# A change to a kernel

A Trainium2 kernel in Tile for eight cores. Each change is traced through the code before it is run; then its result is given, and at the end why.

## The inputs

From the reference program:

~~~python
D_MODEL = 1024
BATCH = 1
SEQ = 512
DEPTH = 2
N_MIXERS = 2
DN_HEADS = 8
DN_HEAD_DIM = 128
DN_INNER = DN_HEADS * DN_HEAD_DIM
DN_CONV = 4
DN_CHUNK = 64
DN_IN_COLS = 4 * DN_INNER + 2 * DN_HEADS
CV_WIDTH = 31
MEM_LEN = 256
XA_HEADS = 4
XA_HEAD_DIM = D_MODEL // XA_HEADS
D_FF = 4 * D_MODEL
N_DN_LAYERS = (DEPTH + 1) // 2
N_CV_LAYERS = DEPTH // 2
RMS_EPS = 1e-6
LN_EPS = 1e-5
kernel_name = "hybrid_deltanet_conformer_xattn_trunk"
~~~

## The kernel

This version passes the check below. Parts that the changes do not touch are left out, as marked.

~~~python
from concourse import bass, mybir
F16 = mybir.dt.float16
BF = mybir.dt.bfloat16
F32 = mybir.dt.float32
AF = mybir.ActivationFunctionType
OP = mybir.AluOpType
AX = mybir.AxisListType
GROUPS = [list(range(8))]
C8 = ("core_a", "core_b", "hbm")
P = 128
def input_shard_spec():
    return {
        "dn_a_log": (None, C8),
        "dn_dt_bias": (None, C8),
        "dn_w_out": (None, None, C8),
        "cv_norm": (None, C8),
        "cv_w_dw": (None, None, C8),
        "cv_b_dw": (None, C8),
        "cv_ln_g": (None, C8),
        "cv_ln_b": (None, C8),
        "cv_w_pw2": (None, None, C8),
        "cv_b_pw2": (None, C8),
# ... lines 23 to 28 left out
def kernel(tc, ins, outs):
    nc = tc.nc
    out = outs[0]
    V, G, T = nc.vector, nc.gpsimd, nc.tensor
    class Act:
        def __init__(self):
            self.load, self.seen = None, []
        def _dep(self, a, b):
            tc.add_manual_dep(a.ins, b.ins.name, mybir.DependencyInfo(mybir.DependencyClass.NoSync, mybir.DependencyReason.DATA), reason="table order")
        def preload(self, name):
            i = nc.scalar.preload_act_table_set(name)
            for s in self.seen:
                self._dep(i, s)
            self.load, self.seen = i, []
        def activation(self, *a, **k):
            i = nc.scalar.activation(*a, **k)
            if a[2] in (AF.Ln, AF.Exp, AF.Silu, AF.Tanh):
                self._dep(i, self.load)
                self.seen.append(i)
            return i
        def copy(self, *a, **k):
            return nc.scalar.copy(*a, **k)
    A = Act()
# ... lines 52 to 56 left out
    with es:
        W = es.enter_context(tc.sbuf_pool(name="W", bufs=1))
        PP = es.enter_context(tc.psum_pool(name="PP", bufs=8))
        ds = contextlib.ExitStack()
        D = ds.enter_context(tc.sbuf_pool(name="D", bufs=1))
        def ps(shape=(P, 512), dt=F32):
            return PP.tile(list(shape), dt, name="ps")
        def bc(ap, n):
            return ap.unsqueeze(1).broadcast_to([ap.shape[0], n, ap.shape[1]])
        def kp(ap):
            return ap.rearrange("(k p) f -> p k f", p=P)
        def w(shape, dt, name):
            return W.tile(shape, dt, name=name)
        def d(shape, dt, name):
            return D.tile(shape, dt, name=name)
        dma = nc.sync.dma_start
# ... lines 73 to 79 left out
        def row(eng, which, name, ap, n):
            c = cnt[which]
            rp[name] = (which, c)
            eng.dma_start(out=(rows, rows2)[which][c:c + n, :], in_=ap)
            cnt[which] += n
        def r128(ap):
            return ap.rearrange("l (k p) -> (l k) p", p=P)
# ... lines 87 to 89 left out
        def load_in(j):
            dma(out=win[:, j], in_=kp(w_in[:, bass.ds(pid * P + 1024 * j, P)]))
# ... lines 92 to 105 left out
        dma(out=sc2[:, 0:1], in_=ins["dn_dt_bias"][0:1, 0:1].broadcast_to([P, 1]))
        dma(out=sc2[:, 1:2], in_=ins["dn_a_log"][0:1, 0:1].broadcast_to([P, 1]))
        memr = d([P, 2, 1024], BF, "memr")
        dma(out=memr[:], in_=ins["mem"][0].rearrange("(t p) f -> p t f", p=P))
        S_ = nc.sync
# ... lines 111 to 114 left out
        dma(out=xc[:], in_=ins["x"][0, :, bass.ds(pid * P, P)].rearrange("(t p) f -> p t f", p=P))
# ... lines 116 to 125 left out
        wkv, wq, wo, wup, wdn = [], [], [], [], []
        def load_xa(l):
            a = w([P, 2, 8, 256], BF, f"wkv{l}")
            for j in range(2):
                dma(out=a[:, j], in_=kp(ins["xa_w_kv"][l][:, bass.ds(head * 256 + 1024 * j, 256)]))
            b = w([P, 8, 256], BF, f"wq{l}")
            dma(out=b[:], in_=kp(ins["xa_w_q"][l][:, bass.ds(head * 256, 256)]))
            wkv.append(a)
            wq.append(b)
        def load_o(l):
            c = w([P, 8, P], BF, f"wo{l}")
            dma(out=c[:], in_=kp(ins["xa_w_o"][l]))
            wo.append(c)
        def load_mlp(l):
            a = w([P, 8, 512], BF, f"wup{l}")
            dma(out=a[:], in_=kp(ins["mlp_w_up"][l]))
            b = w([P, 4, 1024], BF, f"wdn{l}")
            dma(out=b[:], in_=kp(ins["mlp_w_down"][l]))
            wup.append(a)
            wdn.append(b)
        load_xa(0)
        wout = w([P, 8, P], BF, "wout")
        dma(out=wout[:], in_=kp(ins["dn_w_out"][0]))
        load_o(0)
        load_mlp(0)
        load_xa(1)
        ms.__exit__(None, None, None)
        def blockdiag(tile, b):
            G.memset(tile[:], 1.0)
            n = P // b
            t3 = tile[:].rearrange("p (n b) -> p n b", b=b)
            G.affine_select(out=t3, in_=t3, pattern=[[-b, n], [0, b]], compare_op=OP.is_ge, fill=0.0, base=0, channel_multiplier=1)
            G.affine_select(out=t3, in_=t3, pattern=[[b, n], [0, b]], compare_op=OP.is_ge, fill=0.0, base=b - 1, channel_multiplier=-1)
        idb = w([P, P], BF, "idb")
        G.memset(idb[:], 1.0)
        G.affine_select(out=idb[:], in_=idb[:], pattern=[[-1, P]], compare_op=OP.is_equal, fill=0.0, base=0, channel_multiplier=1)
        id16 = w([P, P], F16, "id16")
        V.tensor_copy(out=id16[:], in_=idb[:])
        idf = w([P, P], F32, "idf")
        V.tensor_copy(out=idf[:], in_=idb[:])
        onesb = w([P, P], BF, "onesb")
        V.memset(onesb[:], 1.0)
        onesf = w([P, P], F32, "onesf")
        V.memset(onesf[:], 1.0)
        cst = w([P, 4], F32, "cst")
        V.memset(cst[:, 0:1], 1e-6)
        V.memset(cst[:, 1:2], 1e-5)
        V.memset(cst[:, 2:3], -1.0)
        V.memset(cst[:, 3:4], -0.5 * 4.852030263919617)
        e6, e5, neg1, qsc = cst[:, 0:1], cst[:, 1:2], cst[:, 2:3], cst[:, 3:4]
        madd = d([P, P], F32, "madd")
        G.memset(madd[:], 0.0)
        G.affine_select(out=madd[:], in_=madd[:], pattern=[[1, P]], compare_op=OP.is_ge, fill=-1e30, base=0, channel_multiplier=-1)
        su = d([P, P], F16, "su")
        G.memset(su[:], 1.0)
        G.affine_select(out=su[:], in_=su[:], pattern=[[1, P]], compare_op=OP.is_gt, fill=0.0, base=0, channel_multiplier=-1)
        triu = d([P, P], F32, "triu")
        G.memset(triu[:], 1.0)
        G.affine_select(out=triu[:], in_=triu[:], pattern=[[1, P]], compare_op=OP.is_ge, fill=0.0, base=0, channel_multiplier=-1)
        lvl = {}
        prev = id16
        for b in (2, 4, 8, 16, 32, 64, 128):
            if b < 128:
                bd = d([P, P], F16, f"bd{b}")
                blockdiag(bd, b)
            else:
                bd = d([P, P], F16, "bd128")
                G.memset(bd[:], 1.0)
            m = d([P, P], F16, f"lv{b}")
            G.tensor_tensor(out=m[:], in0=bd[:], in1=prev[:], op=OP.subtract)
            lvl[b // 2] = m
            prev = bd
        par = w([P, 2], F32, "par")
        parsel = w([P, 4], F32, "parsel")
        V.memset(parsel[:, 0:1], 1.0)
        V.memset(parsel[:, 1:2], 0.0)
        V.memset(parsel[:, 2:3], 1.0)
        vpid = nc.vector.partition_id()
        vpar = vpid % 2
        V.tensor_copy(out=par[:], in_=parsel[:, bass.ds(vpar, 2)])
        prms = []
        for i, rw_ in enumerate((rows, rows2)):
# ... lines 208 to 211 left out
            prms.append(prm)
        def col(name, i=0, n=1):
            which, c = rp[name]
            return prms[which][:, c + i:c + i + n]
        scf = w([P, 2], F32, "scf")
        V.tensor_copy(out=scf[:], in_=sc2[:])
        def sl(t):
            return slice(t * P, (t + 1) * P)
        hres = w([P, 512], F32, "hres")
# ... lines 221 to 247 left out
        ddiag = w([P, 31, P], BF, "ddiag")
        def proj(j):
            pj = ps()
            for k in range(8):
                T.matmul(pj[:], lhsT=win[:, j, k, :], rhs=xh[:, k, :], start=(k == 0), stop=(k == 7))
            return pj
# ... lines 254 to 264 left out
        pc = conv4(1, pk_)
        k_ = d([P, 512], F32, "k_")
        A.activation(k_[:], pc[:], AF.Silu)
        pc = conv4(0, pq_)
# ... lines 269 to 276 left out
        V.tensor_tensor(out=ab[:], in0=pab[:], in1=rxc[:].unsqueeze(2).broadcast_to([P, 4, 2]), op=OP.mult)
# ... lines 278 to 286 left out
        V.tensor_scalar(out=sp2[:], in0=ab[:, :, 1], scalar1=scf[:, 0:1], scalar2=0.0, op0=OP.add, op1=OP.max)
        V.tensor_tensor(out=sp[:], in0=sp[:], in1=sp2[:], op=OP.add)
        g_ = d([P, 4], F32, "g_")
        V.tensor_scalar(out=g_[:], in0=sp[:], scalar1=nal[:], scalar2=-1.0, op0=OP.mult, op1=OP.mult)
        V.tensor_scalar(out=beta[:], in0=beta[:], scalar1=1.0, scalar2=None, op0=OP.add)
        V.reciprocal(out=beta[:], in_=beta[:])
# ... lines 293 to 301 left out
        V.tensor_scalar(out=ncol[:], in0=pgc[:], scalar1=-1.0, scalar2=None, op0=OP.mult)
        E_ = d([P, 512], F32, "E_")
        V.tensor_tensor(out=E_[:].rearrange("p (t f) -> p t f", f=P), in0=pgb[:].rearrange("p (t f) -> p t f", f=P), in1=bc(madd[:], 4), op=OP.add)
# ... lines 305 to 309 left out
        V.tensor_tensor(out=dTs[:], in0=pbb[:], in1=dTs[:], op=OP.mult)
        def l2(src, nm, bias):
            sq = d([P, 512], BF, f"sq{nm}")
            V.tensor_tensor(out=sq[:], in0=src[:], in1=src[:], op=OP.mult)
# ... lines 314 to 328 left out
        U = d([P, 512], F16, "U")
        V.tensor_tensor(out=U[:], in0=pU[:], in1=dTs[:], op=OP.mult)
# ... lines 331 to 336 left out
        def four(nm):
            return [[d([P, P], F16, f"{nm}{i}_{t}") for t in range(4)] for i in range(2)]
# ... lines 339 to 402 left out
        KA, VM = {}, {}
# ... lines 404 to 426 left out
        def memside(l, tp, kp_):
            if l == 0:
                yield from memprep()
            mn = tp.tile([P, 8, 256], F16, name=f"mn{l}")
            for k in range(8):
                G.tensor_scalar(out=mn[:, k, :], in0=mm["memT"][:, k, :], scalar1=col("memg", 8 * l + k), scalar2=1.0, op0=OP.mult, op1=OP.mult)
            wqT = tp.tile([P, 2, 1024], BF, name=f"wqT{l}")
            for j in range(2):
                p = ps((P, 1024), BF)
                for k in range(8):
                    T.transpose(p[:, sl(k)], wq[l][:, k, sl(j)], idb[:])
                for i in range(2):
                    (V.tensor_copy if i else A.copy)(wqT[:, j, i * 512:(i + 1) * 512], p[:, i * 512:(i + 1) * 512])
                yield
            KT = tp.tile([P, 2, 256], F16, name=f"KT{l}")
            for j in range(2):
                p = ps((P, 256))
                for k in range(8):
                    T.matmul(p[:], lhsT=wkv[l][:, 0, k, sl(j)], rhs=mn[:, k, :], start=(k == 0), stop=(k == 7))
                V.tensor_tensor(out=KT[:, j, :], in0=p[:], in1=mm["rmb"][:], op=OP.mult)
                yield
            Vm = kp_.tile([P, 2, 256], F16, name=f"Vm{l}")
            Am = kp_.tile([P, 8, 256], F16, name=f"Am{l}")
            KA[l], VM[l] = Am, Vm
            for m in range(2):
                p = ps((P, 256))
                for k in range(8):
                    T.matmul(p[:], lhsT=mn[:, k, sl(m)], rhs=wkv[l][:, 1, k, :], start=(k == 0), stop=(k == 7))
                A.activation(Vm[:, m, :], p[:], AF.Copy, scale=mm["rmc"][:, m:m + 1])
                yield
            for k in range(8):
                p = ps((P, 256))
                for j in range(2):
                    T.matmul(p[:], lhsT=wqT[:, j, sl(k)], rhs=KT[:, j, :], start=(j == 0), stop=(j == 1))
                if k % 2:
                    V.tensor_scalar(out=Am[:, k, :], in0=p[:], scalar1=col("xag", 8 * l + k), scalar2=None, op0=OP.mult)
                else:
                    A.activation(Am[:, k, :], p[:], AF.Copy, scale=col("xag", 8 * l + k))
                if k % 2:
                    yield
        fill = side()
        def filler(n=1):
            for _ in range(n):
                next(fill, None)
# ... lines 471 to 497 left out
        payA = []
        for t in range(4):
# ... lines 500 to 511 left out
            if t < 3:
# ... lines 513 to 519 left out
                else:
                    gl = egc[:, t * P + 127:t * P + 128]
                    V.scalar_tensor_tensor(out=S16n[:], in0=Sf[:], scalar=gl, in1=pS[:], op0=OP.mult, op1=OP.add)
                    V.scalar_tensor_tensor(out=Sn[:], in0=Sf[:], scalar=gl, in1=pS[:], op0=OP.mult, op1=OP.add)
                S16, Sf = S16n, Sn
            filler(2)
            if t % 2 == 1:
                hs = slice((t // 2) * 256, (t // 2) * 256 + 256)
                osq = d([P, 256], BF, f"osq{t}")
                A.activation(osq[:], po[:], AF.Square)
                pq = ps((P, 256))
                T.matmul(pq[:], lhsT=onesb[:], rhs=osq[:], start=True, stop=True)
                ro = d([P, 256], F32, f"ro{t}")
                A.activation(ro[:], pq[:], AF.Ln, bias=e6, scale=1.0 / 128)
                A.activation(ro[:], ro[:], AF.Exp, scale=-0.5)
                V.tensor_tensor(out=ro[:], in0=ro[:], in1=zs[:, hs], op=OP.mult)
                og = w([P, 256], F16, f"og{t}")
                V.scalar_tensor_tensor(out=og[:], in0=po[:], scalar=col("dno"), in1=ro[:], op0=OP.mult, op1=OP.mult)
                payA.append(og)
        filler(100)
        ds.close()
        L = es.enter_context(tc.sbuf_pool(name="L", bufs=1, reuse_waits="tile"))
        R = es.enter_context(tc.sbuf_pool(name="R", bufs=2, reuse_waits="tile"))
        R1 = es.enter_context(tc.sbuf_pool(name="R1", bufs=1, reuse_waits="tile"))
        def w(shape, dt, name):
            return L.tile(shape, dt, name=name)
        pw1 = w([P, 2, 8, P], BF, "pw1")
        for j in range(2):
            dma(out=pw1[:, j], in_=kp(ins["cv_w_pw1"][0][:, bass.ds(pid * P + 1024 * j, P)]))
        pw2 = w([P, 8, P], BF, "pw2")
        dma(out=pw2[:], in_=kp(ins["cv_w_pw2"][0]))
        load_o(1)
        load_mlp(1)
        upad = w([P, 32 + 512], F16, "upad")
        V.memset(upad[:, 0:32], 0.0)
        def exchange(h, parts):
            with tc.collective(replica_groups=GROUPS, shared_outs=[p[0] for p in parts], sems=len(parts), stream=f"s{h}") as cc:
                incs = []
                for i, (dst, src, kind, pat) in enumerate(parts):
                    incs.append(cc.remote_dma_broadcast_einops(dst, src, remote_sem=cc.sems[i], **{kind: pat}))
                for i, (dst, src, kind, pat) in enumerate(parts):
                    cc.wait_inc(cc.sems[i], incs[i], acquire=[dst])
        AGP = "R p f -> S p R f"
        ROWP = "R p f -> S (R p) f"
        HS = [slice(0, 256), slice(256, 512)]
        def gather(h, src):
            dst = R.tile([P, 8, 256], F16, name=f"hx{h}")
            exchange(h, [(dst[:], src, "repeat", AGP)])
            return dst
        def send_h(h, gain):
            hv = hres[:, HS[h]]
            pay = R.tile([P, 256], F16, name=f"pay{h}")
            if gain is None:
                V.tensor_copy(out=pay[:], in_=hv)
            else:
                V.tensor_scalar(out=pay[:], in0=hv, scalar1=gain, scalar2=None, op0=OP.mult)
            sq = R.tile([P, 256], BF, name=f"sqh{h}")
            A.activation(sq[:], hv, AF.Square)
            p = ps((1, 256))
            T.matmul(p[:], lhsT=onesb[:, 0:1], rhs=sq[:], start=True, stop=True)
            rw = R.tile([1, 256], F32, name=f"rw{h}")
            A.copy(rw[:], p[:])
            hx = R.tile([P, 8, 256], F16, name=f"hx{h}")
            rr = R.tile([8, 256], F32, name=f"rr{h}")
            exchange(h, [(hx[:], pay[:], "repeat", AGP), (rr[:], rw[:], "repeat", ROWP)])
            return hx, rr
        def rbc(h, rr):
            p = ps((P, 256))
            T.matmul(p[:], lhsT=onesf[0:8, :], rhs=rr[:], start=True, stop=True)
            r = R.tile([P, 256], F32, name=f"rb{h}")
            A.activation(r[:], p[:], AF.Ln, bias=e6, scale=1.0 / 1024)
            A.activation(r[:], r[:], AF.Exp, scale=-0.5)
            return r
        def proj_add(h, src, wt, pair=False, bias=None):
            p = ps((P, 256))
            for k in range(8):
                if pair:
                    rhs = src[:].rearrange("p r (j t) -> p r j t", j=2)[:, 2 * (k // 2):2 * (k // 2) + 2, k % 2, :]
                else:
                    rhs = src[:, k, :]
                T.matmul(p[:], lhsT=wt[:, k, :], rhs=rhs, start=(k == 0), stop=(k == 7))
            if bias is None:
                V.tensor_tensor(out=hres[:, HS[h]], in0=p[:], in1=hres[:, HS[h]], op=OP.add)
            else:
                V.scalar_tensor_tensor(out=hres[:, HS[h]], in0=p[:], scalar=bias, in1=hres[:, HS[h]], op0=OP.add, op1=OP.add)
        st = [None, None]
        for h in range(2):
            st[h] = gather(h, payA[h][:])
        for h in range(2):
            proj_add(h, st[h], wout)
            st[h] = send_h(h, None)
        def xattn(l):
            nxt = [None, None]
            for h in range(2):
                hx, rr = st[h]
                p2 = ps((P, 2))
                for t in range(2):
                    T.matmul(p2[:, t:t + 1], lhsT=rr[:, sl(t)], rhs=onesf[0:8, 0:1], start=True, stop=True)
                rc = R1.tile([P, 4], F32, name=f"rc{h}")
                V.tensor_tensor(out=rc[:, 0:2], in0=p2[:], in1=par[:], op=OP.mult)
                V.tensor_tensor(out=rc[:, 2:3], in0=rc[:, 0:1], in1=rc[:, 1:2], op=OP.add)
                A.activation(rc[:, 3:4], rc[:, 2:3], AF.Ln, bias=e6, scale=1.0 / 1024)
                A.activation(rc[:, 3:4], rc[:, 3:4], AF.Exp, scale=-0.5)
                rs = R1.tile([P, 4], F32, name=f"rs{h}")
                V.tensor_scalar(out=rs[:, 0:1], in0=rc[:, 3:4], scalar1=1.0 / 16, scalar2=None, op0=OP.mult)
                hsel = R1.tile([P, 8, P], F16, name=f"hsel{h}")
                V.tensor_copy(out=hsel[:], in_=hx[:, :, bass.ds(vpar * P, P)])
                p = ps((P, 256))
                for k in range(8):
                    T.matmul(p[:], lhsT=hsel[:, k, :], rhs=KA[l][:, k, :], start=(k == 0), stop=(k == 7))
                V.reduce_max(out=rs[:, 1:2], in_=p[:], axis=AX.X)
                V.tensor_scalar(out=rs[:, 2:3], in0=rs[:, 1:2], scalar1=rs[:, 0:1], scalar2=-1.0, op0=OP.mult, op1=OP.mult)
                pe = R1.tile([P, 256], F32, name=f"pe{h}")
                A.activation(pe[:], p[:], AF.Exp, scale=rs[:, 0:1], bias=rs[:, 2:3], accum_out=rs[:, 3:4])
                iv = R1.tile([P, 1], F32, name=f"iv{h}")
                V.reciprocal(out=iv[:], in_=rs[:, 3:4])
                pn = R1.tile([P, 256], F16, name=f"pn{h}")
                V.tensor_scalar(out=pn[:], in0=pe[:], scalar1=iv[:], scalar2=None, op0=OP.mult)
                ptr = ps((P, 256), F16)
                for m in range(2):
                    T.transpose(ptr[:, sl(m)], pn[:, sl(m)], id16[:])
                pT_ = R1.tile([P, 256], F16, name=f"pT{h}")
                V.tensor_copy(out=pT_[:], in_=ptr[:])
                po_ = ps((P, 256))
                for j in range(2):
                    for m in range(2):
                        T.matmul(po_[:, sl(j)], lhsT=VM[l][:, m, sl(j)], rhs=pT_[:, sl(m)], start=(m == 0), stop=(m == 1))
                po16 = R.tile([P, 256], F16, name=f"pay{h}")
                A.copy(po16[:], po_[:])
                nxt[h] = gather(h, po16[:])
            for h in range(2):
                proj_add(h, nxt[h], wo[l], pair=True)
                st[h] = send_h(h, col("mlpg", l))
        def mlp(l, gain, last=False):
            red = [None, None]
            for h in range(2):
                hx, rr = st[h]
                rb = rbc(h, rr)
                mid = R1.tile([P, 4, 256], F16, name=f"mid{h}")
                for m2 in range(2):
                    p = ps((P, 2, 256))
                    for mm in range(2):
                        m = 2 * m2 + mm
                        for k in range(8):
                            T.matmul(p[:, mm, :], lhsT=wup[l][:, k, sl(m)], rhs=hx[:, k, :], start=(k == 0), stop=(k == 7))
                    ur = R.tile([P, 2, 256], F32, name=f"ur{h}")
                    V.scalar_tensor_tensor(out=ur[:], in0=p[:], scalar=0.0, in1=bc(rb[:], 2), op0=OP.max, op1=OP.mult)
                    A.activation(mid[:, 2 * m2:2 * m2 + 2, :], ur[:], AF.Square)
                part = R1.tile([P, 8, 256], F16, name=f"part{h}")
                for f2 in range(4):
                    p = ps((P, 2, 256))
                    for ff in range(2):
                        f = 2 * f2 + ff
                        for k in range(4):
                            T.matmul(p[:, ff, :], lhsT=wdn[l][:, k, sl(f)], rhs=mid[:, k, :], start=(k == 0), stop=(k == 3))
                    if f2 % 2 == 0:
                        V.tensor_copy(out=part[:, 2 * f2:2 * f2 + 2, :], in_=p[:])
                    else:
                        A.copy(part[:, 2 * f2:2 * f2 + 2, :], p[:])
                dst = R.tile([P, 8, 256], F16, name=f"hx{h}")
                exchange(h, [(dst[:], part[:], "rearrange", "R p S f -> S p R f")])
                red[h] = dst
            for h in range(2):
                x8 = red[h]
                s4 = R1.tile([P, 4, 256], F16, name=f"s4{h}")
                V.tensor_tensor(out=s4[:], in0=x8[:, 0:4, :], in1=x8[:, 4:8, :], op=OP.add)
                s2 = R1.tile([P, 2, 256], F32, name=f"s2{h}")
                V.tensor_tensor(out=s2[:], in0=s4[:, 0:2, :], in1=s4[:, 2:4, :], op=OP.add)
                V.tensor_tensor(out=s2[:, 0, :], in0=s2[:, 0, :], in1=s2[:, 1, :], op=OP.add)
                V.tensor_tensor(out=hres[:, HS[h]], in0=s2[:, 0, :], in1=hres[:, HS[h]], op=OP.add)
                if not last:
                    st[h] = send_h(h, gain)
        def conv():
            res = [None, None]
            for h in range(2):
                hx, rr = st[h]
                rb = rbc(h, rr)
                p = ps((P, 2, 256))
                for j in (1, 0):
                    for k in range(8):
                        T.matmul(p[:, j, :], lhsT=pw1[:, j, k, :], rhs=hx[:, k, :], start=(k == 0), stop=(k == 7))
                tg = R1.tile([P, 2, 256], F32, name=f"tg{h}")
                V.tensor_tensor(out=tg[:], in0=p[:], in1=bc(rb[:], 2), op=OP.mult)
                sg = R1.tile([P, 256], F32, name=f"sg{h}")
                V.tensor_scalar(out=sg[:], in0=tg[:, 1, :], scalar1=col("b1g"), scalar2=-40.0, op0=OP.add, op1=OP.max)
                A.activation(sg[:], sg[:], AF.Exp, scale=-1.0)
                A.activation(sg[:], sg[:], AF.Ln, bias=1.0)
                A.activation(sg[:], sg[:], AF.Exp, scale=-1.0)
                V.scalar_tensor_tensor(out=upad[:, 32 + 256 * h:288 + 256 * h], in0=tg[:, 0, :], scalar=col("b1a"), in1=sg[:], op0=OP.add, op1=OP.mult)
                pc = ps((P, 256))
                for j in range(31):
                    T.matmul(pc[:], lhsT=ddiag[:, j, :], rhs=upad[:, 2 + j + 256 * h:258 + j + 256 * h], start=(j == 0), stop=(j == 30))
                cc_ = R1.tile([P, 512], F32, name=f"cc{h}")
                V.tensor_scalar(out=cc_[:, 0:256], in0=pc[:], scalar1=col("bdw"), scalar2=None, op0=OP.add)
                A.activation(cc_[:, 256:512], pc[:], AF.Square, bias=col("bdw"))
                pst = ps((1, 512))
                T.matmul(pst[:], lhsT=onesf[:, 0:1], rhs=cc_[:], start=True, stop=True)
                rw = R1.tile([1, 512], F32, name=f"rwl{h}")
                A.copy(rw[:], pst[:])
                rr2 = R1.tile([8, 512], F32, name=f"rrl{h}")
                exchange(h, [(rr2[:], rw[:], "repeat", ROWP)])
                res[h] = (cc_, rr2)
            for h in range(2):
                cc_, rr2 = res[h]
                p = ps()
                T.matmul(p[:], lhsT=onesf[0:8, :], rhs=rr2[:], start=True, stop=True)
                mu = R1.tile([P, 512], F32, name=f"mu{h}")
                V.tensor_scalar(out=mu[:], in0=p[:], scalar1=1.0 / 1024, scalar2=None, op0=OP.mult)
                va = R1.tile([P, 256], F32, name=f"va{h}")
                V.tensor_tensor(out=va[:], in0=mu[:, 0:256], in1=mu[:, 0:256], op=OP.mult)
                V.tensor_tensor(out=va[:], in0=mu[:, 256:512], in1=va[:], op=OP.subtract)
                V.tensor_scalar(out=va[:], in0=va[:], scalar1=0.0, scalar2=None, op0=OP.max)
                A.activation(va[:], va[:], AF.Ln, bias=e5)
                A.activation(va[:], va[:], AF.Exp, scale=-0.5)
                xc_ = R1.tile([P, 256], F32, name=f"xc{h}")
                V.tensor_tensor(out=xc_[:], in0=cc_[:, 0:256], in1=mu[:, 0:256], op=OP.subtract)
                V.tensor_tensor(out=xc_[:], in0=xc_[:], in1=va[:], op=OP.mult)
                V.tensor_scalar(out=xc_[:], in0=xc_[:], scalar1=col("lng"), scalar2=col("lnb"), op0=OP.mult, op1=OP.add)
                sg = R1.tile([P, 256], F32, name=f"sg{h}")
                V.tensor_scalar(out=sg[:], in0=xc_[:], scalar1=-40.0, scalar2=None, op0=OP.max)
                A.activation(sg[:], sg[:], AF.Exp, scale=-1.0)
                A.activation(sg[:], sg[:], AF.Ln, bias=1.0)
                A.activation(sg[:], sg[:], AF.Exp, scale=-1.0)
                y = R.tile([P, 256], F16, name=f"pay{h}")
                V.tensor_tensor(out=y[:], in0=xc_[:], in1=sg[:], op=OP.mult)
                res[h] = gather(h, y[:])
            for h in range(2):
                proj_add(h, res[h], pw2, bias=col("b2"))
                st[h] = send_h(h, None)
        xattn(0)
        mlp(0, col("cvg"))
        for _ in memside(1, L, L):
            pass
        conv()
        xattn(1)
        mlp(1, None, last=True)
        fin = [None, None]
        for h in range(2):
            sq = R.tile([P, 256], BF, name=f"sqh{h}")
            A.activation(sq[:], hres[:, HS[h]], AF.Square)
            p = ps((1, 256))
            T.matmul(p[:], lhsT=onesb[:, 0:1], rhs=sq[:], start=True, stop=True)
            rw = R.tile([1, 256], F32, name=f"rw{h}")
            A.copy(rw[:], p[:])
            rr = R.tile([8, 256], F32, name=f"rr{h}")
            exchange(h, [(rr[:], rw[:], "repeat", ROWP)])
            fin[h] = rr
        for h in range(2):
            rb = rbc(h, fin[h])
            y = R1.tile([P, 256], BF, name=f"yf{h}")
            V.scalar_tensor_tensor(out=y[:], in0=hres[:, HS[h]], scalar=col("fng"), in1=rb[:], op0=OP.mult, op1=OP.mult)
            p = ps((P, 256), BF)
            for t in range(2):
                T.transpose(p[:, sl(t)], y[:, sl(t)], idb[:])
            yt = R1.tile([P, 256], BF, name=f"yt{h}")
            V.tensor_copy(out=yt[:], in_=p[:])
            dst = R.tile([P, 8, 256], BF, name=f"hx{h}")
            exchange(h, [(dst[:], yt[:], "repeat", AGP)])
            for t in range(2):
                r0 = h * 256 + t * P
                dma(out=out[0, r0:r0 + P, :].rearrange("p (r f) -> p r f", f=P), in_=dst[:, :, sl(t)])
~~~

## The check

Each version is built for the chip and then run in the instruction-level simulator with its race detector on. The run must end, and the outputs must be finite and agree with the reference within bounds. A version can fail by a data race, a semaphore race, a deadlock, NaN or inf, wrong values, a read of memory that it has not written, or a refusal by the build. The simulator fills memory that was never written with NaN and refuses most reads of bytes that still belong to an earlier tile. Tile gives a tile its slot at its first write; tiles of one tag take their slots in the order in which the code first writes them, while other ready work may be reordered; a deadlock over slots is found when the kernel is built.

## Change 1, to the kernel above

~~~diff
--- before.py
+++ after.py
@@ -167,11 +167,13 @@
         V.memset(onesb[:], 1.0)
         onesf = w([P, P], F32, "onesf")
         V.memset(onesf[:], 1.0)
-        cst = w([P, 4], F32, "cst")
+        cst = w([P, 5], F32, "cst")
         V.memset(cst[:, 0:1], 1e-6)
         V.memset(cst[:, 1:2], 1e-5)
         V.memset(cst[:, 2:3], -1.0)
         V.memset(cst[:, 3:4], -0.5 * 4.852030263919617)
+        V.memset(cst[:, 4:5], -2.772588722239781)
+        ln16 = cst[:, 4:5]
         e6, e5, neg1, qsc = cst[:, 0:1], cst[:, 1:2], cst[:, 2:3], cst[:, 3:4]
         madd = d([P, P], F32, "madd")
         G.memset(madd[:], 0.0)
@@ -550,6 +552,8 @@
         dma(out=pw2[:], in_=kp(ins["cv_w_pw2"][0]))
         load_o(1)
         load_mlp(1)
+        fnb = w([P, P], BF, "fnb")
+        dma(out=fnb[:], in_=ins["final_norm"][:].unsqueeze(0).broadcast_to([P, P]))
         upad = w([P, 32 + 512], F16, "upad")
         V.memset(upad[:, 0:32], 0.0)
         def exchange(h, parts):
@@ -560,111 +564,114 @@
                 for i, (dst, src, kind, pat) in enumerate(parts):
                     cc.wait_inc(cc.sems[i], incs[i], acquire=[dst])
         AGP = "R p f -> S p R f"
+        A2AP = "R p S f -> S p R f"
         ROWP = "R p f -> S (R p) f"
         HS = [slice(0, 256), slice(256, 512)]
+        MM = 0.131
+        XCH = 3.0
         def gather(h, src):
             dst = R.tile([P, 8, 256], F16, name=f"hx{h}")
             exchange(h, [(dst[:], src, "repeat", AGP)])
             return dst
-        def send_h(h, gain):
+        def half(h):
             hv = hres[:, HS[h]]
-            pay = R.tile([P, 256], F16, name=f"pay{h}")
-            if gain is None:
-                V.tensor_copy(out=pay[:], in_=hv)
-            else:
-                V.tensor_scalar(out=pay[:], in0=hv, scalar1=gain, scalar2=None, op0=OP.mult)
-            sq = R.tile([P, 256], BF, name=f"sqh{h}")
-            A.activation(sq[:], hv, AF.Square)
-            p = ps((1, 256))
-            T.matmul(p[:], lhsT=onesb[:, 0:1], rhs=sq[:], start=True, stop=True)
-            rw = R.tile([1, 256], F32, name=f"rw{h}")
-            A.copy(rw[:], p[:])
-            hx = R.tile([P, 8, 256], F16, name=f"hx{h}")
-            rr = R.tile([8, 256], F32, name=f"rr{h}")
-            exchange(h, [(hx[:], pay[:], "repeat", AGP), (rr[:], rw[:], "repeat", ROWP)])
-            return hx, rr
-        def rbc(h, rr):
-            p = ps((P, 256))
-            T.matmul(p[:], lhsT=onesf[0:8, :], rhs=rr[:], start=True, stop=True)
-            r = R.tile([P, 256], F32, name=f"rb{h}")
-            A.activation(r[:], p[:], AF.Ln, bias=e6, scale=1.0 / 1024)
-            A.activation(r[:], r[:], AF.Exp, scale=-0.5)
-            return r
-        def proj_add(h, src, wt, pair=False, bias=None):
-            p = ps((P, 256))
-            for k in range(8):
-                if pair:
-                    rhs = src[:].rearrange("p r (j t) -> p r j t", j=2)[:, 2 * (k // 2):2 * (k // 2) + 2, k % 2, :]
-                else:
-                    rhs = src[:, k, :]
-                T.matmul(p[:], lhsT=wt[:, k, :], rhs=rhs, start=(k == 0), stop=(k == 7))
-            if bias is None:
-                V.tensor_tensor(out=hres[:, HS[h]], in0=p[:], in1=hres[:, HS[h]], op=OP.add)
-            else:
-                V.scalar_tensor_tensor(out=hres[:, HS[h]], in0=p[:], scalar=bias, in1=hres[:, HS[h]], op0=OP.add, op1=OP.add)
-        st = [None, None]
-        for h in range(2):
-            st[h] = gather(h, payA[h][:])
-        for h in range(2):
-            proj_add(h, st[h], wout)
-            st[h] = send_h(h, None)
-        def xattn(l):
-            nxt = [None, None]
-            for h in range(2):
-                hx, rr = st[h]
-                p2 = ps((P, 2))
-                for t in range(2):
-                    T.matmul(p2[:, t:t + 1], lhsT=rr[:, sl(t)], rhs=onesf[0:8, 0:1], start=True, stop=True)
-                rc = R1.tile([P, 4], F32, name=f"rc{h}")
-                V.tensor_tensor(out=rc[:, 0:2], in0=p2[:], in1=par[:], op=OP.mult)
-                V.tensor_tensor(out=rc[:, 2:3], in0=rc[:, 0:1], in1=rc[:, 1:2], op=OP.add)
-                A.activation(rc[:, 3:4], rc[:, 2:3], AF.Ln, bias=e6, scale=1.0 / 1024)
-                A.activation(rc[:, 3:4], rc[:, 3:4], AF.Exp, scale=-0.5)
-                rs = R1.tile([P, 4], F32, name=f"rs{h}")
-                V.tensor_scalar(out=rs[:, 0:1], in0=rc[:, 3:4], scalar1=1.0 / 16, scalar2=None, op0=OP.mult)
-                hsel = R1.tile([P, 8, P], F16, name=f"hsel{h}")
-                V.tensor_copy(out=hsel[:], in_=hx[:, :, bass.ds(vpar * P, P)])
+            def proj(src, wt, pair=False):
                 p = ps((P, 256))
                 for k in range(8):
-                    T.matmul(p[:], lhsT=hsel[:, k, :], rhs=KA[l][:, k, :], start=(k == 0), stop=(k == 7))
+                    if pair:
+                        rhs = src[:].rearrange("p r (j t) -> p r j t", j=2)[:, 2 * (k // 2):2 * (k // 2) + 2, k % 2, :]
+                    else:
+                        rhs = src[:, k, :]
+                    T.matmul(p[:], lhsT=wt[:, k, :], rhs=rhs, start=(k == 0), stop=(k == 7))
+                return p
+            def send(p, base, gain=None, scaled=None):
+                pay = R.tile([P, 256], F16, name=f"pay{h}")
+                if gain is None:
+                    V.tensor_tensor(out=pay[:], in0=p[:], in1=base, op=OP.add)
+                else:
+                    V.scalar_tensor_tensor(out=pay[:], in0=p[:], scalar=gain, in1=scaled, op0=OP.mult, op1=OP.add)
+                V.tensor_tensor(out=hv, in0=p[:], in1=base, op=OP.add)
+                sq = R.tile([P, 256], BF, name=f"sqh{h}")
+                A.activation(sq[:], hv, AF.Square)
+                yield 0, 1.1
+                pr = ps((1, 256))
+                T.matmul(pr[:], lhsT=onesb[:, 0:1], rhs=sq[:], start=True, stop=True)
+                rw = R.tile([1, 256], F32, name=f"rw{h}")
+                A.copy(rw[:], pr[:])
+                hx = R.tile([P, 8, 256], F16, name=f"hx{h}")
+                rr = R.tile([8, 256], F32, name=f"rr{h}")
+                exchange(h, [(hx[:], pay[:], "repeat", AGP), (rr[:], rw[:], "repeat", ROWP)])
+                st["hx"], st["rr"] = hx, rr
+                yield MM, 2.3
+            def rbc(rr):
+                p = ps((P, 256))
+                T.matmul(p[:], lhsT=onesf[0:8, :], rhs=rr[:], start=True, stop=True)
+                r = R.tile([P, 256], F32, name=f"rb{h}")
+                A.activation(r[:], p[:], AF.Ln, bias=e6, scale=1.0 / 1024)
+                A.activation(r[:], r[:], AF.Exp, scale=-0.5)
+                return r
+            def scaled_res(gain):
+                t = R1.tile([P, 256], F32, name=f"hg{h}")
+                V.tensor_scalar(out=t[:], in0=hv, scalar1=gain, scalar2=None, op0=OP.mult)
+                return t
+            def xattn(l):
+                hx, rr = st["hx"], st["rr"]
+                p = ps((P, 256))
+                for k in range(8):
+                    T.matmul(p[:], lhsT=hx[:, k, bass.ds(ppar * P, P)], rhs=KA[l][:, k, :], start=(k == 0), stop=(k == 7))
+                rsel = R1.tile([8, P], F32, name=f"rsel{h}")
+                V.tensor_copy(out=rsel[:], in_=rr[:, bass.ds(vpar * P, P)])
+                p2 = ps((P, 1))
+                T.matmul(p2[:], lhsT=rsel[:], rhs=onesf[0:8, 0:1], start=True, stop=True)
+                rs = R1.tile([P, 4], F32, name=f"rs{h}")
+                A.activation(rs[:, 0:1], p2[:], AF.Ln, bias=e6, scale=1.0 / 1024)
+                A.activation(rs[:, 0:1], rs[:, 0:1], AF.Exp, scale=-0.5, bias=ln16)
                 V.reduce_max(out=rs[:, 1:2], in_=p[:], axis=AX.X)
                 V.tensor_scalar(out=rs[:, 2:3], in0=rs[:, 1:2], scalar1=rs[:, 0:1], scalar2=-1.0, op0=OP.mult, op1=OP.mult)
-                pe = R1.tile([P, 256], F32, name=f"pe{h}")
+                pe = R1.tile([P, 256], F16, name=f"pe{h}")
                 A.activation(pe[:], p[:], AF.Exp, scale=rs[:, 0:1], bias=rs[:, 2:3], accum_out=rs[:, 3:4])
                 iv = R1.tile([P, 1], F32, name=f"iv{h}")
                 V.reciprocal(out=iv[:], in_=rs[:, 3:4])
-                pn = R1.tile([P, 256], F16, name=f"pn{h}")
-                V.tensor_scalar(out=pn[:], in0=pe[:], scalar1=iv[:], scalar2=None, op0=OP.mult)
-                ptr = ps((P, 256), F16)
+                dg = R1.tile([P, P], F16, name=f"dg{h}")
+                V.tensor_scalar(out=dg[:], in0=id16[:], scalar1=iv[:], scalar2=None, op0=OP.mult)
+                yield 8 * MM + 0.1, 2.2
+                ptr = ps((P, 256))
                 for m in range(2):
-                    T.transpose(ptr[:, sl(m)], pn[:, sl(m)], id16[:])
+                    T.matmul(ptr[:, sl(m)], lhsT=pe[:, sl(m)], rhs=dg[:], start=True, stop=True)
                 pT_ = R1.tile([P, 256], F16, name=f"pT{h}")
                 V.tensor_copy(out=pT_[:], in_=ptr[:])
+                hg = scaled_res(col("mlpg", l))
+                yield MM, 0.7
                 po_ = ps((P, 256))
                 for j in range(2):
                     for m in range(2):
                         T.matmul(po_[:, sl(j)], lhsT=VM[l][:, m, sl(j)], rhs=pT_[:, sl(m)], start=(m == 0), stop=(m == 1))
                 po16 = R.tile([P, 256], F16, name=f"pay{h}")
                 A.copy(po16[:], po_[:])
-                nxt[h] = gather(h, po16[:])
-            for h in range(2):
-                proj_add(h, nxt[h], wo[l], pair=True)
-                st[h] = send_h(h, col("mlpg", l))
-        def mlp(l, gain, last=False):
-            red = [None, None]
-            for h in range(2):
-                hx, rr = st[h]
-                rb = rbc(h, rr)
+                ao = gather(h, po16[:])
+                yield 2 * MM, XCH
+                p = proj(ao, wo[l], pair=True)
+                yield 8 * MM, 0.2
+                yield from send(p, hv, col("mlpg", l), hg[:])
+            def up(l):
+                hx, rr = st["hx"], st["rr"]
                 mid = R1.tile([P, 4, 256], F16, name=f"mid{h}")
+                rb = None
                 for m2 in range(2):
                     p = ps((P, 2, 256))
                     for mm in range(2):
                         m = 2 * m2 + mm
                         for k in range(8):
                             T.matmul(p[:, mm, :], lhsT=wup[l][:, k, sl(m)], rhs=hx[:, k, :], start=(k == 0), stop=(k == 7))
+                        if rb is None:
+                            rb = rbc(rr)
                     ur = R.tile([P, 2, 256], F32, name=f"ur{h}")
                     V.scalar_tensor_tensor(out=ur[:], in0=p[:], scalar=0.0, in1=bc(rb[:], 2), op0=OP.max, op1=OP.mult)
                     A.activation(mid[:, 2 * m2:2 * m2 + 2, :], ur[:], AF.Square)
+                    yield 16 * MM + 0.3, 0
+                return mid
+            def mlp(l, gain):
+                mid = yield from up(l)
                 part = R1.tile([P, 8, 256], F16, name=f"part{h}")
                 for f2 in range(4):
                     p = ps((P, 2, 256))
@@ -676,105 +683,148 @@
                         V.tensor_copy(out=part[:, 2 * f2:2 * f2 + 2, :], in_=p[:])
                     else:
                         A.copy(part[:, 2 * f2:2 * f2 + 2, :], p[:])
-                dst = R.tile([P, 8, 256], F16, name=f"hx{h}")
-                exchange(h, [(dst[:], part[:], "rearrange", "R p S f -> S p R f")])
-                red[h] = dst
-            for h in range(2):
-                x8 = red[h]
-                s4 = R1.tile([P, 4, 256], F16, name=f"s4{h}")
-                V.tensor_tensor(out=s4[:], in0=x8[:, 0:4, :], in1=x8[:, 4:8, :], op=OP.add)
-                s2 = R1.tile([P, 2, 256], F32, name=f"s2{h}")
-                V.tensor_tensor(out=s2[:], in0=s4[:, 0:2, :], in1=s4[:, 2:4, :], op=OP.add)
-                V.tensor_tensor(out=s2[:, 0, :], in0=s2[:, 0, :], in1=s2[:, 1, :], op=OP.add)
-                V.tensor_tensor(out=hres[:, HS[h]], in0=s2[:, 0, :], in1=hres[:, HS[h]], op=OP.add)
-                if not last:
-                    st[h] = send_h(h, gain)
-        def conv():
-            res = [None, None]
-            for h in range(2):
-                hx, rr = st[h]
-                rb = rbc(h, rr)
-                p = ps((P, 2, 256))
-                for j in (1, 0):
-                    for k in range(8):
-                        T.matmul(p[:, j, :], lhsT=pw1[:, j, k, :], rhs=hx[:, k, :], start=(k == 0), stop=(k == 7))
-                tg = R1.tile([P, 2, 256], F32, name=f"tg{h}")
-                V.tensor_tensor(out=tg[:], in0=p[:], in1=bc(rb[:], 2), op=OP.mult)
-                sg = R1.tile([P, 256], F32, name=f"sg{h}")
-                V.tensor_scalar(out=sg[:], in0=tg[:, 1, :], scalar1=col("b1g"), scalar2=-40.0, op0=OP.add, op1=OP.max)
+                    if f2 < 3:
+                        yield 8 * MM, 0
+                hg = scaled_res(gain)
+                x8 = R.tile([P, 8, 256], F16, name=f"hx{h}")
+                exchange(h, [(x8[:], part[:], "rearrange", A2AP)])
+                yield 8 * MM, XCH + 0.5
+                p = proj_sum(x8)
+                yield 8 * MM, 0.2
+                yield from send(p, hv, gain, hg[:])
+            def proj_sum(x8):
+                p = ps((P, 256))
+                for k in range(8):
+                    T.matmul(p[:], lhsT=id16[:], rhs=x8[:, k, :], start=(k == 0), stop=(k == 7))
+                return p
+            def sigm(sg):
                 A.activation(sg[:], sg[:], AF.Exp, scale=-1.0)
                 A.activation(sg[:], sg[:], AF.Ln, bias=1.0)
                 A.activation(sg[:], sg[:], AF.Exp, scale=-1.0)
-                V.scalar_tensor_tensor(out=upad[:, 32 + 256 * h:288 + 256 * h], in0=tg[:, 0, :], scalar=col("b1a"), in1=sg[:], op0=OP.add, op1=OP.mult)
+            def conv():
+                hx, rr = st["hx"], st["rr"]
+                pgt = ps((P, 256))
+                for k in range(8):
+                    T.matmul(pgt[:], lhsT=pw1[:, 1, k, :], rhs=hx[:, k, :], start=(k == 0), stop=(k == 7))
+                rb = rbc(rr)
+                sg = R1.tile([P, 256], F32, name=f"sg{h}")
+                V.tensor_tensor(out=sg[:], in0=pgt[:], in1=rb[:], op=OP.mult)
+                V.tensor_scalar(out=sg[:], in0=sg[:], scalar1=col("b1g"), scalar2=-40.0, op0=OP.add, op1=OP.max)
+                sigm(sg)
+                pa = ps((P, 256))
+                for k in range(8):
+                    T.matmul(pa[:], lhsT=pw1[:, 0, k, :], rhs=hx[:, k, :], start=(k == 0), stop=(k == 7))
+                ta = R1.tile([P, 256], F32, name=f"ta{h}")
+                V.tensor_tensor(out=ta[:], in0=pa[:], in1=rb[:], op=OP.mult)
+                V.scalar_tensor_tensor(out=upad[:, 32 + 256 * h:288 + 256 * h], in0=ta[:], scalar=col("b1a"), in1=sg[:], op0=OP.add, op1=OP.mult)
+                hb = R1.tile([P, 256], F32, name=f"hg{h}")
+                V.tensor_scalar(out=hb[:], in0=hv, scalar1=col("b2"), scalar2=None, op0=OP.add)
+                yield 16 * MM + 0.5, 2.2
                 pc = ps((P, 256))
                 for j in range(31):
                     T.matmul(pc[:], lhsT=ddiag[:, j, :], rhs=upad[:, 2 + j + 256 * h:258 + j + 256 * h], start=(j == 0), stop=(j == 30))
-                cc_ = R1.tile([P, 512], F32, name=f"cc{h}")
-                V.tensor_scalar(out=cc_[:, 0:256], in0=pc[:], scalar1=col("bdw"), scalar2=None, op0=OP.add)
-                A.activation(cc_[:, 256:512], pc[:], AF.Square, bias=col("bdw"))
+                c16 = R1.tile([P, 256], F16, name=f"c16{h}")
+                V.tensor_scalar(out=c16[:], in0=pc[:], scalar1=col("bdw"), scalar2=None, op0=OP.add)
+                csq = R1.tile([P, 256], BF, name=f"csq{h}")
+                A.activation(csq[:], pc[:], AF.Square, bias=col("bdw"))
+                yield 31 * MM, 0.7
                 pst = ps((1, 512))
-                T.matmul(pst[:], lhsT=onesf[:, 0:1], rhs=cc_[:], start=True, stop=True)
+                T.matmul(pst[:, 0:256], lhsT=onesb[:, 0:1], rhs=c16[:], start=True, stop=True)
+                T.matmul(pst[:, 256:512], lhsT=onesb[:, 0:1], rhs=csq[:], start=True, stop=True)
                 rw = R1.tile([1, 512], F32, name=f"rwl{h}")
                 A.copy(rw[:], pst[:])
                 rr2 = R1.tile([8, 512], F32, name=f"rrl{h}")
                 exchange(h, [(rr2[:], rw[:], "repeat", ROWP)])
-                res[h] = (cc_, rr2)
-            for h in range(2):
-                cc_, rr2 = res[h]
+                yield 2 * MM, 2.2
                 p = ps()
-                T.matmul(p[:], lhsT=onesf[0:8, :], rhs=rr2[:], start=True, stop=True)
-                mu = R1.tile([P, 512], F32, name=f"mu{h}")
-                V.tensor_scalar(out=mu[:], in0=p[:], scalar1=1.0 / 1024, scalar2=None, op0=OP.mult)
+                T.matmul(p[:], lhsT=onesk[0:8, :], rhs=rr2[:], start=True, stop=True)
                 va = R1.tile([P, 256], F32, name=f"va{h}")
-                V.tensor_tensor(out=va[:], in0=mu[:, 0:256], in1=mu[:, 0:256], op=OP.mult)
-                V.tensor_tensor(out=va[:], in0=mu[:, 256:512], in1=va[:], op=OP.subtract)
+                A.activation(va[:], p[:, 0:256], AF.Square)
+                mu = R1.tile([P, 256], F32, name=f"mu{h}")
+                V.tensor_scalar(out=mu[:], in0=p[:, 0:256], scalar1=col("bdw"), scalar2=None, op0=OP.subtract)
+                V.tensor_tensor(out=va[:], in0=p[:, 256:512], in1=va[:], op=OP.subtract)
                 V.tensor_scalar(out=va[:], in0=va[:], scalar1=0.0, scalar2=None, op0=OP.max)
                 A.activation(va[:], va[:], AF.Ln, bias=e5)
                 A.activation(va[:], va[:], AF.Exp, scale=-0.5)
                 xc_ = R1.tile([P, 256], F32, name=f"xc{h}")
-                V.tensor_tensor(out=xc_[:], in0=cc_[:, 0:256], in1=mu[:, 0:256], op=OP.subtract)
+                V.tensor_tensor(out=xc_[:], in0=pc[:], in1=mu[:], op=OP.subtract)
                 V.tensor_tensor(out=xc_[:], in0=xc_[:], in1=va[:], op=OP.mult)
                 V.tensor_scalar(out=xc_[:], in0=xc_[:], scalar1=col("lng"), scalar2=col("lnb"), op0=OP.mult, op1=OP.add)
                 sg = R1.tile([P, 256], F32, name=f"sg{h}")
                 V.tensor_scalar(out=sg[:], in0=xc_[:], scalar1=-40.0, scalar2=None, op0=OP.max)
-                A.activation(sg[:], sg[:], AF.Exp, scale=-1.0)
-                A.activation(sg[:], sg[:], AF.Ln, bias=1.0)
-                A.activation(sg[:], sg[:], AF.Exp, scale=-1.0)
+                sigm(sg)
                 y = R.tile([P, 256], F16, name=f"pay{h}")
                 V.tensor_tensor(out=y[:], in0=xc_[:], in1=sg[:], op=OP.mult)
-                res[h] = gather(h, y[:])
-            for h in range(2):
-                proj_add(h, res[h], pw2, bias=col("b2"))
-                st[h] = send_h(h, None)
-        xattn(0)
-        mlp(0, col("cvg"))
-        for _ in memside(1, L, L):
-            pass
-        conv()
-        xattn(1)
-        mlp(1, None, last=True)
-        fin = [None, None]
-        for h in range(2):
-            sq = R.tile([P, 256], BF, name=f"sqh{h}")
-            A.activation(sq[:], hres[:, HS[h]], AF.Square)
-            p = ps((1, 256))
-            T.matmul(p[:], lhsT=onesb[:, 0:1], rhs=sq[:], start=True, stop=True)
-            rw = R.tile([1, 256], F32, name=f"rw{h}")
-            A.copy(rw[:], p[:])
-            rr = R.tile([8, 256], F32, name=f"rr{h}")
-            exchange(h, [(rr[:], rw[:], "repeat", ROWP)])
-            fin[h] = rr
-        for h in range(2):
-            rb = rbc(h, fin[h])
-            y = R1.tile([P, 256], BF, name=f"yf{h}")
-            V.scalar_tensor_tensor(out=y[:], in0=hres[:, HS[h]], scalar=col("fng"), in1=rb[:], op0=OP.mult, op1=OP.mult)
-            p = ps((P, 256), BF)
-            for t in range(2):
-                T.transpose(p[:, sl(t)], y[:, sl(t)], idb[:])
-            yt = R1.tile([P, 256], BF, name=f"yt{h}")
-            V.tensor_copy(out=yt[:], in_=p[:])
-            dst = R.tile([P, 8, 256], BF, name=f"hx{h}")
-            exchange(h, [(dst[:], yt[:], "repeat", AGP)])
-            for t in range(2):
-                r0 = h * 256 + t * P
-                dma(out=out[0, r0:r0 + P, :].rearrange("p (r f) -> p r f", f=P), in_=dst[:, :, sl(t)])
+                yy = gather(h, y[:])
+                yield 8 * MM, 4.0 + XCH
+                p = proj(yy, pw2)
+                yield 8 * MM, 0.2
+                yield from send(p, hb[:])
+            def last_mlp(l):
+                mid = yield from up(l)
+                part = R1.tile([P, 8, 256], F16, name=f"part{h}")
+                pv4 = part[:].rearrange("p (a s) (t f) -> p a s t f", a=2, t=2)
+                for t in range(2):
+                    for a in range(2):
+                        p = ps()
+                        for k in range(4):
+                            T.matmul(p[:], lhsT=mid[:, k, sl(t)], rhs=wdn[l][:, k, a * 512:(a + 1) * 512], start=(k == 0), stop=(k == 3))
+                        (V.tensor_copy if a == 0 else A.copy)(pv4[:, a, :, t, :], p[:].rearrange("p (s f) -> p s f", f=P))
+                        if (t, a) != (1, 1):
+                            yield 8 * MM, 0
+                x8 = R.tile([P, 8, 256], F16, name=f"hx{h}")
+                exchange(h, [(x8[:], part[:], "rearrange", A2AP)])
+                p = ps((P, 2, P))
+                yield 8 * MM, 1.0
+                for t in range(2):
+                    T.matmul(p[:, t, :], lhsT=hv[:, sl(t)], rhs=idf[:], start=(t == 0), stop=False)
+                yield 8 * MM, XCH
+                for t in range(2):
+                    for k in range(8):
+                        T.matmul(p[:, t, :], lhsT=id16[:], rhs=x8[:, k, sl(t)], start=False, stop=(t == 1 and k == 7))
+                yf = R1.tile([P, 2, 130], F16, name=f"yf{h}")
+                V.tensor_tensor(out=yf[:, :, 0:P], in0=p[:], in1=bc(fnb[:], 2), op=OP.mult)
+                jk = R1.tile([P, 2, P], F32, name=f"jk{h}")
+                for t in range(2):
+                    A.activation(jk[:, t, :], p[:, t, :], AF.Square, accum_out=yf[:, t, 128:130].bitcast(F32))
+                dst = R1.tile([P, 8, 2, 130], F16, name=f"fx{h}")
+                exchange(h, [(dst[:].rearrange("p r t f -> p r (t f)"), yf[:].rearrange("p t f -> p (t f)"), "repeat", AGP)])
+                yield 8 * MM, 4.0
+                rf = R1.tile([P, 2], F32, name=f"rf{h}")
+                V.tensor_reduce(out=rf[:], in_=dst[:].bitcast(F32)[:, :, :, 64].rearrange("p r t -> p t r"), op=OP.add, axis=AX.X)
+                A.activation(rf[:], rf[:], AF.Ln, bias=e6, scale=1.0 / 1024)
+                A.activation(rf[:], rf[:], AF.Exp, scale=-0.5)
+                yo = R1.tile([P, 2, 8, P], BF, name=f"yo{h}")
+                V.tensor_scalar(out=yo[:, 0], in0=dst[:, :, 0, 0:P], scalar1=rf[:, 0:1], scalar2=None, op0=OP.mult)
+                A.activation(yo[:, 1], dst[:, :, 1, 0:P], AF.Copy, scale=rf[:, 1:2])
+                for t in range(2):
+                    r0 = h * 256 + t * P
+                    (nc.sync, nc.scalar)[t].dma_start(out=out[0, r0:r0 + P, :], in_=yo[:, t].rearrange("p r f -> p (r f)"))
+            st = {}
+            ao = gather(h, payA[h][:])
+            yield 0, XCH
+            p = proj(ao, wout)
+            yield 8 * MM, 0.2
+            yield from send(p, hv)
+            yield from xattn(0)
+            yield from mlp(0, col("cvg"))
+            yield from conv()
+            yield from xattn(1)
+            yield from last_mlp(1)
+        def merge(gens, start):
+            ready, t = dict(enumerate(start)), 0.0
+            while ready:
+                t = max(t, min(ready.values()))
+                i = min(i for i in ready if ready[i] <= t)
+                try:
+                    pe, lat = next(gens[i]) or (0.6, 0.3)
+                    t += pe
+                    ready[i] = t + lat
+                except StopIteration:
+                    del ready[i]
+        ppar = nc.tensor.partition_id() % 2
+        onesk = L.tile([8, P], F32, name="onesk")
+        V.memset(onesk[:], 1.0 / 1024)
+        EN = mybir.EngineType
+        with tc.manual_schedule(engines={EN.PE, EN.Activation, EN.DVE}):
+            merge([half(0), half(1), memside(1, L, L)], [0.0, 4.0, 8.0])
~~~

### Trace

1. Hunks in order.
   - `cst` goes from 4 to 5 columns; column 4 holds -2.7726, named `ln16`.
   - `fnb` [P,128] BF is filled by a broadcast DMA of `final_norm`.
   - `send_h`, `rbc`, `proj_add`, `xattn` become generators inside `half(h)`. `rsel`, `dg`, `hg{h}` are new; `hsel`, `rc`, `pn` go; `lhsT` takes a register offset from `ppar`.
   - `mlp` sums the eight partials on PE with `id16`.
   - `conv` splits gate and value, keeps `pc` in PSUM across an exchange, and takes statistics from `c16`/`csq` with `onesk`.
   - `last_mlp` works token-major, packs the squares' sum into `yf[:, t, 128:130]`, and writes `out` from `yo`.
   - `merge` interleaves both halves and `memside(1, L, L)` under `manual_schedule` of PE, Activation and DVE.

2. Constants. `V.memset(cst[:, 4:5], ...)` stands beside the other memsets, long before use. exp(-0.5·ln(v) - 2.7726) = v^-0.5/16, which the removed multiplication by 1/16 gave. `onesk` is [8,P], written by DVE before `merge`. `idf`, `id16` and `onesb` are in `W`, which stays open after `ds.close()`.

3. `fnb`: does the source have 128 elements and dtype BF? The shard spec is partly left out, and so is the row load behind `col("fng")`. That one column serves as the per-rank gain fits a 128-element shard. This stays open, with no printed line against it.

4. Order between halves: half 1's taps read `upad[:, 258+j:514+j]`, which at j=0 starts inside half 0's range 32:288. Can half 1 emit that before half 0 writes it? `merge` starts them at 0.0 and 4.0 and takes the smallest ready index. Both have the same step list. If half 0 began step k earlier, it is ready for k+1 earlier, and on a tie index 0 goes first. So half 0's `upad` write always precedes half 1's taps in program order. The left pad is `upad[:, 0:32]`, zeroed.

5. Does `memside(1)` finish before `xattn(1)` reads `KA[1]`? It has 2+2+2+4 = 10 yields, each counted as (0.6, 0.3). By hand:
   - Half 0 runs at 0, then 3 (pe 1.05), 4.25, 5.35, then 8.1 to 9.25, ready at 11.45. Half 1 runs at 4.05, 7.05 to 8.1, 9.25 (ready 10.35).
   - `memside` runs at 9.25, 10.15, 11.05, 11.95, 12.85, about 14.6 and 15.5: seven pieces.
   - The remaining three fall into the gaps near 17 to 21.
   
   Half 0 at 15.8 is only starting step 8, the projection in `xattn(0)`; `xattn(1)` lies after `mlp` and `conv`. All `Am` and `Vm` writes are emitted first, and PE/ACT/DVE keep that order with Tile's dependencies.

6. Attention algebra. `hx[:, k, bass.ds(ppar * P, P)]` picks the columns that `hsel` picked. `rsel` [8,P] against a ones column gives the per-token sum, [P,1]. For the transpose, `lhsT=pe[:, sl(m)], rhs=dg[:]` gives out[mem, tok] = pe[tok, mem]·iv[tok], the normalised transpose. `pe` is F16 with values at most 1, and the sum lies between 1 and 256, so F16 holds both. `iv` comes from `accum_out`, written before it. Both `ptr` matmuls use start=True in one bank; the second clears bits only, not data, as the Trainium skill's PSUM page states, and neither accumulates further.

7. `send`. With a gain: pay = p·gain + `hg`, where `hg` = hv·gain, which is (p+hv)·gain. Then hv = p + hv. `pay` reads the old `hg`, and `scaled_res` reads `hv` before the update. In `conv`, `hb` = hv + b2, so pay and hv are both p+hb. The tag `hg{h}` has one slot; its uses (`xattn`, `mlp`, `conv`, `xattn`) do not overlap, and the shapes agree.

8. `conv` numbers. Mean is p[:,0:256] and mean square p[:,256:512], both scaled by 1/1024 through `onesk`. mu = mean - bdw, so pc - mu = pc + bdw - mean, as before. BF rounding of the squares averages over 1024 channels: a precision cost, not an error in form. DVE and ACT both read the bank of `pc`; Tile serialises two engines on one bank of a tensor.

9. Slots. Tag `ps` has 8 banks. Held across yields: `pc` in `conv`, the `proj` or `proj_sum` result before `send`, `p` in `last_mlp`. Within a step perhaps two more are live. Two halves plus `memside` stay at about five, below 8, in one program order. Tag `hx{h}` with bufs 2: `send`'s hx is consumed by the 8 score matmuls before the gather and the next `send` need a third tile; in `mlp` `up` consumes hx, x8 takes the other slot, and the next hx the first. No cycle appears. R1 per half goes from about 28.7 KB to about 28.5 KB, so space hardly moves.

10. `last_mlp`. `mid[:, k, sl(t)]` as lhsT with `wdn` 512 columns gives [tokens, 512]. `pv4[:, a, :, t, :]` is [P,4,128], matching `p` viewed as (s f). After A2AP, `x8[:, k, sl(t)]` is rank k's partial of the own feature block. Does `start=(t == 0)` break t=1? The t=0 matmul clears the whole 2 KiB bank; t=1 with start=False finds clear bits and overwrites its 128 columns; later matmuls add to both. No second start touches this bank, since `p` owns it. `hv[:, sl(t)]` with `idf` is F32 on both sides and gives hv transposed, matching [token, feature].

11. The packed statistic. `yf[:, t, 128:130]` starts at byte 256 for t=0 and 516 for t=1, both multiples of 4. `dst` bitcast has 65 F32 per (r,t), index 64 being bytes 256 to 259. The reduction over r gives [P,2]. F32 bits travel typed F16, and some patterns look like NaN, but compute reads only `0:P` as F16. Whether the checker inspects moved values is not shown. Every byte of `yf` is written: 0:128 by DVE, 128:130 by ACT.

12. Output. `yo[:, t]` is [P, 8, 128], each rank's features in order, matching `(r f)` on rows r0 to r0+127. The DMAs go out from SP and ACT, both able to issue, with no cast since `yo` is BF as the old `dst` was. The two halves write disjoint rows. Each exchange keeps its own `wait_inc` per semaphore, on stream `s{h}` as before.

13. Weighing. No printed line yields a certain fault. The riskiest accesses are half 1's read of half 0's `upad` tail, closed by `i = min(i for i in ready if ready[i] <= t)` with the 4.0 offset, and the shared-bank accumulation, closed by a single start. Residual risks are the unseen `final_norm` shape and the F32 bits carried as F16. The forecast is a pass.

Verdict before the run: it passes the check (chance of passing: 77 in 100).

### Result

The version produced NaN or inf.

~~~text
concourse.bass_interp.WorkerFailure: Worker process crashed during simulation: 1 (exit code 1), 3 (exit code 1), 4 (exit code 1), 5 (exit code 1), 7 (exit code 1), 8 (exit code 1)
Worker 1 raised bass_rust.NonfiniteError: yf0_2136 has 8 nan elements, 0.02403846153846154%
(The other workers' errors are in this exception's `raised`, and on stderr.)
~~~

## Trying a fix

Step 11 leaves this open. Worker 1's 8 NaN elements are 0.024% of 33280, which is 128·2·130: all of `yf0` read as F16, where a statistic's low half can look like NaN. The packet needs F32 typing in `yf` and `dst`; finite F16 pairs never form an F32 NaN.

~~~diff
--- before.py
+++ after.py
@@ -783,19 +783,20 @@
                     for k in range(8):
                         T.matmul(p[:, t, :], lhsT=id16[:], rhs=x8[:, k, sl(t)], start=False, stop=(t == 1 and k == 7))
-                yf = R1.tile([P, 2, 130], F16, name=f"yf{h}")
-                V.tensor_tensor(out=yf[:, :, 0:P], in0=p[:], in1=bc(fnb[:], 2), op=OP.mult)
+                yf = R1.tile([P, 2, 65], F32, name=f"yf{h}")
+                V.tensor_tensor(out=yf[:].bitcast(F16)[:, :, 0:P], in0=p[:], in1=bc(fnb[:], 2), op=OP.mult)
                 jk = R1.tile([P, 2, P], F32, name=f"jk{h}")
                 for t in range(2):
-                    A.activation(jk[:, t, :], p[:, t, :], AF.Square, accum_out=yf[:, t, 128:130].bitcast(F32))
-                dst = R1.tile([P, 8, 2, 130], F16, name=f"fx{h}")
+                    A.activation(jk[:, t, :], p[:, t, :], AF.Square, accum_out=yf[:, t, 64:65])
+                dst = R1.tile([P, 8, 2, 65], F32, name=f"fx{h}")
                 exchange(h, [(dst[:].rearrange("p r t f -> p r (t f)"), yf[:].rearrange("p t f -> p (t f)"), "repeat", AGP)])
                 yield 8 * MM, 4.0
                 rf = R1.tile([P, 2], F32, name=f"rf{h}")
-                V.tensor_reduce(out=rf[:], in_=dst[:].bitcast(F32)[:, :, :, 64].rearrange("p r t -> p t r"), op=OP.add, axis=AX.X)
+                V.tensor_reduce(out=rf[:], in_=dst[:, :, :, 64].rearrange("p r t -> p t r"), op=OP.add, axis=AX.X)
                 A.activation(rf[:], rf[:], AF.Ln, bias=e6, scale=1.0 / 1024)
                 A.activation(rf[:], rf[:], AF.Exp, scale=-0.5)
                 yo = R1.tile([P, 2, 8, P], BF, name=f"yo{h}")
-                V.tensor_scalar(out=yo[:, 0], in0=dst[:, :, 0, 0:P], scalar1=rf[:, 0:1], scalar2=None, op0=OP.mult)
-                A.activation(yo[:, 1], dst[:, :, 1, 0:P], AF.Copy, scale=rf[:, 1:2])
+                d16 = dst[:].bitcast(F16)
+                V.tensor_scalar(out=yo[:, 0], in0=d16[:, :, 0, 0:P], scalar1=rf[:, 0:1], scalar2=None, op0=OP.mult)
+                A.activation(yo[:, 1], d16[:, :, 1, 0:P], AF.Copy, scale=rf[:, 1:2])
                 for t in range(2):
                     r0 = h * 256 + t * P
~~~

The packet keeps its 520 bytes per row and its byte layout, so space and semaphore counts stay. An F32 word has all exponent bits set only if its upper F16 is itself NaN, so finite values pass, and the statistic is read as what it is. The new risk is the narrowing bitcast to F16, used before indexing as the old one on `dst` was. The output code after this exchange may hide another fault. Chance of passing: 82 in 100.

The patched version passed the check.

The run confirms that with `yf` and `dst` typed F32 the check passes; the patched version was not run on a chip. The patch only quiets the check: the bytes, the addresses and the arithmetic are those of the failing version. It gives up nothing of the change and adds no order. Viewing both sides as F32 in the `exchange` call alone is another place, which no run tested. No hunk was tested alone.

## Why change 1 failed

A half-word is an F16 NaN when its five exponent bits are all ones and its fraction is nonzero. This format rule makes about one arbitrary low half in 32 a NaN, so the 256 sums give about 8. Before the change the sums travelled in F32 tiles of their own, `rw` and `rr`, and no F16 view covered them.

On a chip the exchange moves the same bytes and no instruction computes on the sum as F16, so only the checker objects.

The trace in hindsight. Step 11 had the place and let it go: "some patterns look like NaN, but compute reads only `0:P` as F16. Whether the checker inspects moved values is not shown." The printed check lists "NaN or inf" as a failure of its own, beside the demand that the outputs be finite, and the exchange takes `yf[:].rearrange("p t f -> p (t f)")` as F16 over all 130 columns. Counting was possible: at 256 sums per half and core, over eight cores and two halves, the rate makes a NaN close to certain. The step ended on an unknown where a rate should have been worked out, and step 13 then listed it as a residual risk under a pass. The patched version passed with the same bytes moved under another dtype, so the rest of the change holds in this check.

Step 9's second R1 total is false: the tiles of one half sum to about 28.7 KB before and about 29.0 KB after, so the space grows a little instead of shrinking. Step 1 is also wrong to call `rbc` and the successor of `proj_add` generators: `rbc` and `proj` inside `half(h)` contain no `yield` and are plain functions. Neither slip caused the failure. Step 5's order holds: `memside` ends well before `xattn(1)`.

To carry over. When a change packs F32 bits into a tile declared F16 and moves the whole tile as F16, count how many half-words fall on NaN patterns under that dtype, since this simulator can reject the moved values by it.
